# A change to a kernel

A Trainium2 kernel in Tile. Each change is traced through the code before it is run; then its result is given, and at the end why.

## The inputs

From the reference program:

~~~python
D_MODEL = 1024
BATCH = 1
SEQ = 1024
DEPTH = 1
HEAD_DIM = 64
ROPE_THETA = 10000.0
EPS = 1e-6
ATTN_SCALE = HEAD_DIM ** -0.5
Q_BLOCK = 128
DSA_HEADS = 8
DSA_Q_RANK = 256
DSA_KV_RANK = 128
IDX_HEADS = 8
IDX_DIM = 64
IDX_SCALE = IDX_HEADS ** -0.5 * IDX_DIM ** -0.5
DSA_TOPK_MAX = 256
NSA_HEADS = 8
NSA_KV_HEADS = 2
NSA_GROUP = NSA_HEADS // NSA_KV_HEADS
CMP_BLOCK = 32
CMP_STRIDE = 16
SLC_BLOCK = 64
SLC_COUNT = 16
WINDOW = 512
FORCE_BONUS = 1e4
MIX_WIDTH = DSA_HEADS * HEAD_DIM + NSA_HEADS * HEAD_DIM
IN_SIZES = (DSA_Q_RANK, DSA_KV_RANK, IDX_DIM, IDX_HEADS,
            NSA_HEADS * HEAD_DIM, 3 * 2 * NSA_KV_HEADS * HEAD_DIM, NSA_HEADS * 3)
IN_WIDTH = sum(IN_SIZES)
MEM_LEN = 256
XATTN_HEADS = 4
XATTN_HEAD_DIM = 128
D_FF = 4 * D_MODEL
kernel_name = "hybrid_dsa_nsa_memory_block"
~~~

The reference program's inputs, by name, type and shape:

~~~text
x: float32 [1, 1024, 1024]
mem: float32 [1, 256, 1024]
norm1_g: float32 [1, 1024]
w_in: float32 [1, 1024, 1760]
dsa_cq_g: float32 [1, 256]
dsa_ckv_g: float32 [1, 128]
w_dsa_uq: float32 [1, 256, 512]
w_dsa_ukv: float32 [1, 128, 128]
w_idx_q: float32 [1, 256, 512]
idx_k_ln_g: float32 [1, 64]
idx_k_ln_b: float32 [1, 64]
dsa_qn_g: float32 [1, 64]
dsa_kn_g: float32 [1, 64]
nsa_cmp_pe: float32 [1, 2, 32, 64]
w_nsa_cmp: float32 [1, 2, 32, 64, 64]
nsa_qn_g: float32 [1, 64]
nsa_kn_g: float32 [1, 3, 64]
w_out: float32 [1, 1024, 1024]
norm2_g: float32 [1, 1024]
mem_norm_g: float32 [1, 1024]
w_xq: float32 [1, 1024, 512]
w_xk: float32 [1, 1024, 512]
w_xv: float32 [1, 1024, 512]
xq_norm_g: float32 [1, 128]
xk_norm_g: float32 [1, 128]
w_xo: float32 [1, 512, 1024]
norm3_g: float32 [1, 1024]
w_ff_in: float32 [1, 1024, 4096]
w_ff_out: float32 [1, 4096, 1024]
~~~

## The kernel

This version passes the check below. Parts that the changes do not touch are left out, as marked.

~~~python
import math
from contextlib import ExitStack
import numpy as np
import concourse.bass as bass
import concourse.tile as tile
from concourse import mybir
F32 = mybir.dt.float32
F32R = mybir.dt.float32r
BF16 = mybir.dt.bfloat16
U32 = mybir.dt.uint32
I32 = mybir.dt.int32
I16 = mybir.dt.int16
U16 = mybir.dt.uint16
AF = mybir.ActivationFunctionType
ALU = mybir.AluOpType
AX = mybir.AxisListType
PSUM = bass.MemoryType.PSUM
DRAM = bass.MemoryType.DRAM
P = 128
L = 1024
DM = 1024
NT = L // P
BLOCKS = ((0, 2), (2, 3), (5, 3))
EPS = 1e-6
NEG = -1e30
TOPK = 256
IDX_SCALE = 8 ** -0.5 * 64 ** -0.5
XSCALE = 128 ** -0.5
NCMP = 63
KG = 2
NS = 8
RINGS = {
    "p1": {"x4": 4, "relu": 2, "wraw": 3, "whi": 5, "wlo": 4, "c8": 2, "c4": 2, "kraw": 8, "pc": 2},
    "dn": {"x4": 2, "b4": 3, "h": 8, "relu": 2, "wraw": 3, "whi": 6, "wlo": 5},
    "d2": {"x4": 2, "b4": 3, "h": 8, "relu": 2, "wraw": 3, "whi": 6, "wlo": 6},
}
PSUMS = {"p1": {"D": 4, "M": 4}, "main": {"S": 2, "PT": 2, "PV": 1, "D": 2, "M": 1}}
TAGS = {"p1": ("D", "M"), "dn": ("D", "M"), "d2": ("S", "PT")}
PLAN_HEAD = ("ag", "av")
PLAN_MAIN = ("ag",)
PLAN_TAIL = ("ag", "av", "ag")
SLC, WIN, DSA, IDX = 0, 2, 4, 5
_INS = ["x", "mem", "norm1_g", "w_in", "dsa_cq_g", "dsa_ckv_g", "w_dsa_uq", "w_dsa_ukv", "w_idx_q", "idx_k_ln_g",
        "idx_k_ln_b", "dsa_qn_g", "dsa_kn_g", "nsa_cmp_pe", "w_nsa_cmp", "nsa_qn_g", "nsa_kn_g", "w_out", "norm2_g",
        "mem_norm_g", "w_xq", "w_xk", "w_xv", "xq_norm_g", "xk_norm_g", "w_xo", "norm3_g", "w_ff_in", "w_ff_out"]
def shape_constants():
# ... lines 47 to 57 left out
    window[:, :128] = np.where(i[None, :] > i[:, None], 0.0, NEG)
    tt = np.arange(L).reshape(NT, P)
    n = np.arange(64)
    cm = np.where((n[None, None, :] * 16 + 31 <= tt[:, :, None]) & (n < NCMP), 0.0, NEG).astype(np.float32)
    return {
        "c_ident": np.eye(P, dtype=np.float32),
        "c_cos": np.ascontiguousarray(c2.reshape(NT, P, 64).transpose(1, 0, 2)),
        "c_sin": np.ascontiguousarray(s2.reshape(NT, P, 64).transpose(1, 0, 2)),
        "c_ccos": np.concatenate([c2[end], c2[end]], 0),
        "c_csin": np.concatenate([s2[end], s2[end]], 0),
        "c_causal": causal,
        "c_window": window,
        "c_cmask": np.ascontiguousarray(cm.transpose(1, 0, 2)),
    }
TC_ARGS = {"schedule_with_timeline_sim": True}
T_ATT = (40.0, 170.0, 260.0)
T_MEM, T_DENSE, SPLIT1, HEAD = 25.0, 110.0, 200.0, 80.0
def drain(gen):
    for _ in gen:
        pass
def merge(a, b):
    (ga, ta), (gb, tb) = a, b
    da = db = 0.0
    la = lb = True
    while la or lb:
        if la and (not lb or da * tb <= db * ta):
            w = next(ga, None)
            la = w is not None
            da += w or 0.0
        else:
            w = next(gb, None)
            lb = w is not None
            db += w or 0.0
def chain(*gens):
    for x in gens:
        yield from x
def alternate(*streams):
    streams = list(streams)
    i = 0
    while streams:
        i %= len(streams)
        w = next(streams[i], None)
        if w is None:
            streams.pop(i)
        else:
            i += 1
            yield w
def take(gen, amount):
    done = 0.0
    while done < amount:
        w = next(gen, None)
        if w is None:
            return
        done += w
        yield w
def build(nc, tc, I, C, out):
    v, s, g, te = nc.vector, nc.scalar, nc.gpsimd, nc.tensor
    ctx = ExitStack()
    W = {n: I[n][0] for n in I}
    cst = ctx.enter_context(tc.tile_pool(name="cst", bufs=1))
    dr = ctx.enter_context(tc.tile_pool(name="dr", bufs=1, space=DRAM))
    psum = {"pool": None, "n": None}
    at_pool = tc.tile_pool(name="at", bufs=1, side="right", reuse_waits="tile")
    at = at_pool.__enter__()
    p1_pool, p1_psum = tc.tile_pool(name="p1", bufs=1, reuse_waits="tile"), tc.tile_pool(name="ps1", bufs=1, space=PSUM)
    p1 = p1_pool.__enter__()
    psum.update(pool=p1_psum.__enter__(), n=PSUMS["p1"])
    def pst(tag, shape):
        return psum["pool"].tile(shape, F32, tag=tag, name="ps" + tag, bufs=psum["n"][tag])
    def ring(pool, tag, shape, dt=F32):
        n = RINGS[pool.name if isinstance(pool.name, str) else "dn"][tag]
        return pool.tile(shape, dt, tag=tag, name=tag, bufs=n)
    def row(ap):
        return ap[None, :]
    def const(name, shape, pool=cst):
        t = pool.tile(shape, F32, tag=name, name=name)
        nc.sync.dma_start(t, C[name])
        return t
    def const16(name, shape):
        t = at.tile(shape, BF16, tag=name, name=name)
        f = ring(p1, "x4", shape)
        nc.sync.dma_start(f, C[name])
        v.tensor_copy(t, f)
        return t
    def bcast(name, src, w):
        t = cst.tile([P, w], F32, tag=name, name=name)
        nc.sync.dma_start(t, src.to_broadcast([P, w]))
        return t
    def swap(x):
        return halves(x)[..., ::-1, :]
    def halves(x):
        if len(x.shape) == 2:
            return x.rearrange("p (j i) -> p j i", j=2)
        return x.rearrange("p h (j i) -> p h j i", j=2)
    def mm(o, a, b, start, stop):
        te.matmul(o, a, b, start=start, stop=stop)
    def small(pool, tag, w, dt=F32, bufs=2, p=P):
        return pool.tile([p, w], dt, tag=tag, name=tag, bufs=bufs)
    ident = const("c_ident", [P, P])
    mhalf = cst.tile([P, 1], F32, tag="mhalf", name="mhalf")
    v.memset(mhalf, -0.5)
    def rsqrt_of(pool, ss, n, w, tag):
        ms = small(pool, tag + "ms", w)
        v.tensor_scalar(ms, ss, 1.0 / n, EPS, op0=ALU.mult, op1=ALU.add)
        r = small(pool, tag + "r", w)
        g.tensor_tensor(r, ms, mhalf[:, 0:1].to_broadcast([P, w]), op=ALU.pow)
        return r
    def split_ps(src, hi, lo):
        s.activation(hi, src, AF.Copy)
        v.tensor_tensor(lo, src, hi, op=ALU.subtract)
    plan = {"i": 0, "w": PLAN_MAIN}
    def split_w(raw, hi, lo):
        h, l = plan["w"][plan["i"] % len(plan["w"])]
        plan["i"] += 1
        if h == "a":
            s.activation(hi, raw, AF.Copy)
        elif h == "v":
            v.tensor_copy(hi, raw)
        else:
            g.tensor_scalar(hi, raw, 1.0, 1.0, op0=ALU.mult, op1=ALU.mult)
        (v if l == "v" else g).tensor_tensor(lo, raw, hi, op=ALU.subtract)
    def load_w(pool, shape, *srcs):
        raw = ring(pool, "wraw", shape)
        for dst, src in srcs:
            nc.sync.dma_start(dst(raw), src)
        hi, lo = ring(pool, "whi", shape, F32R), ring(pool, "wlo", shape, F32R)
        split_w(raw, hi, lo)
        return hi, lo
    def to_T(pool, x_t, hi, lo, nk):
        for c in range(0, nk, 4):
            m = min(4, nk - c)
            pt = pst(TAGS[pool.name][1], [P, m, P])
            for j in range(m):
                te.transpose(pt[:, j, :], x_t[:, (c + j) * P:(c + j + 1) * P], ident)
            split_ps(pt, hi[:, c:c + m, :], lo[:, c:c + m, :])
    def norm_T(pool, x_t, gb, hi, lo):
        ss = small(pool, "nss", 1)
        xn = ring(pool, "x4", [P, DM])
        s.activation(xn, x_t, AF.Square, accum_out=ss)
        r = rsqrt_of(pool, ss, DM, 1, "n")
        v.scalar_tensor_tensor(xn, x_t, r[:, 0:1], gb, op0=ALU.mult, op1=ALU.mult)
        to_T(pool, xn, hi, lo, DM // P)
    def gemm(pool, xhi, xlo, nk, nt, wsrc, chunks, consume):
        for ci, parts in enumerate(chunks):
            w = sum(n for _, n in parts)
# ... lines 203 to 222 left out
    def xT(pool, nt):
        xh = pool.tile([P, DM // P, nt * P], F32R, tag="xh", name="xh")
        xl = pool.tile([P, DM // P, nt * P], F32R, tag="xl", name="xl")
        return (xh, xl, lambda t, k: xh[:, k, t * P:(t + 1) * P], lambda t, k: xl[:, k, t * P:(t + 1) * P],
                lambda t: (xh[:, :, t * P:(t + 1) * P], xl[:, :, t * P:(t + 1) * P]))
    def gain(pool, src, tag="x4"):
        gb = ring(pool, tag, [P, DM])
        nc.sync.dma_start(gb, row(src).to_broadcast([P, DM]))
        return gb
    cos = const("c_cos", [P, NT, 64], at)
    sin = const("c_sin", [P, NT, 64], at)
    qg = at.tile([P, 3, 64], F32, tag="qg", name="qg")
# ... lines 235 to 237 left out
    qgs = at.tile([P, 3, 64], F32, tag="qgs", name="qgs")
# ... lines 239 to 242 left out
    cmask = const16("c_cmask", [P, NT, 64])
    qraw = [[[dr.tile([P, 4, 256], F32, tag=f"q{k}{t}{c}", name=f"q{k}{t}{c}") for c in range(2)] for t in range(2)]
            for k in range(3)]
    oT_dr = [[dr.tile([P, P], F32, tag=f"o{t}{c}", name=f"o{t}{c}") for c in range(8)] for t in range(NT)]
    KX = [[dr.tile([P, 2, 256], F32R, tag=f"KX{a}{c}", name=f"KX{a}{c}") for c in range(2)] for a in range(2)]
    VX = [[dr.tile([P, 2, 256], F32R, tag=f"VX{a}{c}", name=f"VX{a}{c}") for c in range(2)] for a in range(2)]
    xo_dr = [dr.tile([P, 512], F32, tag=f"xo{t}", name=f"xo{t}") for t in range(NT)]
    def project(pool, pe, st):
# ... lines 251 to 261 left out
        KT = []
# ... lines 263 to 276 left out
        def stage_q(k, c, t, pt):
            if t % 4 == 0:
                qst[:] = [ring(pool, "x4", [P, 4, 256])]
            s.activation(qst[0][:, t % 4, :], pt, AF.Copy)
            if t % 4 == 3:
                nc.sync.dma_start(qraw[k][t // 4][c], qst[0])
        def consume(ci, t, pt):
            T = t0 + t
# ... lines 285 to 316 left out
            if ci in (5, 6):
                b = ci - 5
                V = st["V"][b]
                s.activation(kraw[t][:, 2 * b:2 * b + 2, :], pt[:, :128].rearrange("p (a d) -> p a d", d=64), AF.Copy)
                split_ps(pt[:, 128:256].rearrange("p (a d) -> p a d", d=64), V[:, T, :, 0, :], V[:, T, :, 1, :])
        def w_in(chunks, first):
            return gemm(pool, xhf, xlf, DM // P, nt, W["w_in"], chunks,
                        lambda ci, t, pt: consume(ci + first, t, pt))
# ... lines 325 to 330 left out
        def consume_kv(ci, t, pt):
            s.activation(kraw[t][:, DSA, :], pt[:, :64], AF.Copy)
            split_ps(pt[:, 64:128], st["Vd"][:, t0 + t, 0, :], st["Vd"][:, t0 + t, 1, :])
        yield from gemm(pool, lambda t, k: ckv[0][:, t, :], lambda t, k: ckv[1][:, t, :], 1, nt,
                        W["w_dsa_ukv"], [[(0, 128)]], consume_kv)
        def k_prep():
            for t in range(nt):
                T = t0 + t
# ... lines 339 to 366 left out
    def compress(pool, KT, pe, st, ctab):
        nm = NT * 8
        wc = W["w_nsa_cmp"].rearrange("k l d e -> k d l e")
        for kv in range(2):
# ... lines 371 to 393 left out
            cT = small(pool, "cT", P, p=64).rearrange("p (a n) -> p a n", a=2)
            s.activation(cT, cp[0:64], AF.Identity, bias=cb[:, 1:2])
            c1 = ring(pool, "relu", [P, 2, nm])[0:64]
            s.activation(c1, cp[64:128], AF.Copy)
            v.tensor_tensor(cT[:, :, 0:nm - 1], cT[:, :, 0:nm - 1], c1[:, :, 1:nm], op=ALU.add)
            p2 = pst("M", [P, P])
            if kv == 0:
                te.transpose(p2[:, 0:64], cT.rearrange("p a n -> p (a n)"), ident[0:64, 0:64])
                ta = ring(pool, "relu", [P, 6, 64])
                ss = small(pool, "kcss", 1)
                s.activation(ta[:, 0, :], p2[:, 0:64], AF.Copy)
                s.activation(ta[:, 1, :], p2[:, 0:64], AF.Square, accum_out=ss)
                r = rsqrt_of(pool, ss, 64, 1, "kc")
                v.tensor_tensor(ta[:, 1, :], ta[:, 0, :], ctab[:, 0, :], op=ALU.mult)
                v.tensor_tensor(halves(ta[:, 2, :]), swap(ta[:, 0, :]), halves(ctab[:, 1, :]), op=ALU.mult)
                v.tensor_tensor(ta[:, 1, :], ta[:, 1, :], ta[:, 2, :], op=ALU.add)
                kcd = ta[:, 4:6, :]
                v.tensor_scalar(kcd, ta[:, 1:2, :].to_broadcast([P, 2, 64]), r[:, 0:1], None, op0=ALU.mult)
                p3 = pst("M", [P, 2, 64])
                te.transpose(p3.rearrange("p a n -> p (a n)"), kcd.rearrange("p a n -> p (a n)"), ident)
                Kc = st["Kc"]
                s.activation(Kc, p3, AF.Copy)
                v.tensor_tensor(Kc[64:128], p3[64:128], Kc[64:128], op=ALU.subtract)
            else:
                Vc = st["Vc"]
                for gg in range(2):
                    te.transpose(p2[0:64, gg * 64:(gg + 1) * 64], cT[:, gg, :], ident[0:64, 0:64])
                split_ps(p2[0:64, :].rearrange("p (a d) -> p a d", a=2), Vc[:, :, 0, :], Vc[:, :, 1, :])
            yield 1.0
    def q_prep(aw, t, kind, hg):
        q = small(aw, "qin", 256).rearrange("p (h d) -> p h d", d=64)
        nc.sync.dma_start(q, qraw[kind][t // 4][hg][:, t % 4, :].rearrange("p (h d) -> p h d", d=64))
        ta = small(aw, "qta", 256, bufs=1).rearrange("p (h d) -> p h d", d=64)
        tb = small(aw, "qtb", 256, bufs=1).rearrange("p (h d) -> p h d", d=64)
        scl = None
        if kind == 2:
            A, B = cos[:, t, :], sin[:, t, :]
        else:
            tab = small(aw, "qtab", 128).rearrange("p (a d) -> p a d", d=64)
            g.tensor_tensor(tab[:, 0, :], cos[:, t, :], qg[:, kind, :], op=ALU.mult)
            g.tensor_tensor(tab[:, 1, :], sin[:, t, :], qgs[:, kind, :], op=ALU.mult)
            A, B = tab[:, 0, :], tab[:, 1, :]
            s.activation(ta, q, AF.Square)
            ss = small(aw, "qss", 4)
            v.tensor_reduce(ss, ta, axis=AX.X, op=ALU.add)
            r = rsqrt_of(aw, ss, 64, 4, "q")
            scl = small(aw, "qscl", 8, bufs=3).rearrange("p (a h) -> p a h", a=2)
            v.tensor_scalar(scl[:, 0, :], r, 0.125, None, op0=ALU.mult)
            v.tensor_scalar(scl[:, 1, :], r, -0.125, None, op0=ALU.mult)
        g.tensor_tensor(ta, q, A[:, None, :].to_broadcast([P, 4, 64]), op=ALU.mult)
        v.tensor_tensor(halves(tb), swap(q), halves(B)[:, None, :, :].to_broadcast([P, 4, 2, 32]), op=ALU.mult)
        qd = small(aw, "qd", 512, bufs=1).rearrange("p (h b d) -> p h b d", h=4, b=2)
        v.tensor_tensor(qd, ta[:, :, None, :].to_broadcast([P, 4, 2, 64]),
                        tb[:, :, None, :].to_broadcast([P, 4, 2, 64]), op=ALU.add)
        qh = aw.tile([P, 4, P], F32R, tag="qh", name="qh", bufs=2)
        ql = aw.tile([P, 4, P], F32R, tag="ql", name="ql", bufs=2)
        p2 = pst("PT", [P, 4, P])
        for h in range(4):
            te.transpose(p2[:, h, :], qd[:, h, :, :].rearrange("p b d -> p (b d)"), ident)
        split_ps(p2, qh, ql)
        return qh, ql, scl
    def chunks_of(n):
        if n <= 4:
            return [(0, n)]
        a = (n + 1) // 2
        return [(0, a), (a, n - a)]
    def index_mask(aw, st, t):
        Wd = (t + 1) * P
        acc = small(aw, "isc", L, bufs=1)
        for hg in range(2):
            qh, ql, _ = q_prep(aw, t, 2, hg)
            for h in range(4):
                for c, n in chunks_of(t + 1):
                    sp = pst("S", [P, n * P])
                    mv = st["K"][:, IDX, c * P:(c + n) * P]
                    mm(sp, qh[:, h, :], mv, True, False)
                    mm(sp, ql[:, h, :], mv, False, True)
                    r = small(aw, "ph", 512)
                    s.activation(r[:, :n * P], sp, AF.Relu)
                    dst = acc[:, c * P:(c + n) * P]
                    w = st["wi"][:, t, hg * 4 + h:hg * 4 + h + 1]
                    if hg == 0 and h == 0:
                        v.tensor_scalar(dst, r[:, :n * P], w, None, op0=ALU.mult)
                    else:
                        v.scalar_tensor_tensor(dst, r[:, :n * P], w, dst, op0=ALU.mult, op1=ALU.add)
                yield 0.15 * (t + 1)
        sc = acc[:, :Wd]
        v.tensor_tensor(acc[:, t * P:Wd], acc[:, t * P:Wd], causal[:, 384:512], op=ALU.add)
        bits = sc.bitcast(I16).rearrange("p (n b) -> p n b", b=2)
        mask = small(aw, "dmask", L, BF16)[:, :Wd]
        sgn = mask.bitcast(I16)
# ... lines 485 to 491 left out
        v.memset(th, 32768.0)
        for half, src in enumerate((hi, lo)):
            c = th[:, half:half + 1]
            if half == 1:
                v.tensor_scalar(mask, hi, th[:, 0:1], None, op0=ALU.is_gt, op1=ALU.add, accum_out=cnt)
                v.tensor_tensor(goal, goal, cnt, op=ALU.subtract)
                v.scalar_tensor_tensor(lo, hi, th[:, 0:1], lo, op0=ALU.is_equal, op1=ALU.mult)
            for b in range(15, -1, -1):
                v.tensor_scalar(mask, src, c, None, op0=ALU.is_ge, op1=ALU.add, accum_out=cnt)
                v.tensor_scalar(ok, cnt, goal[:, 0:1], float(1 << b), op0=ALU.is_ge, op1=ALU.mult)
                v.scalar_tensor_tensor(c, ok, 0.5 * (1 << b) * (1 if b else 0) - (1 << b), c, op0=ALU.add, op1=ALU.add)
                yield 0.1
        ti = small(aw, "tki", 2, U32)
        tm, tb = small(aw, "tkm", 1, I32), small(aw, "tkb", 1, U32)
        v.tensor_copy(ti, th)
        v.scalar_tensor_tensor(tb, ti[:, 0:1], 16, ti[:, 1:2], op0=ALU.logical_shift_left, op1=ALU.bitwise_or)
        v.tensor_scalar(tm, tb.bitcast(I32), 31, None, op0=ALU.arith_shift_right)
        v.tensor_scalar(tm, tm, -1, -2147483648, op0=ALU.bitwise_xor, op1=ALU.bitwise_or)
        v.tensor_tensor(tb, tb, tm.bitcast(U32), op=ALU.bitwise_xor)
        thf = tb.bitcast(F32)
        eq = hi.bitcast(BF16)
        v.tensor_scalar(mask, sc, thf, None, op0=ALU.is_gt, op1=ALU.add, accum_out=cnt)
        v.tensor_scalar(cnt, cnt, -1.0, float(TOPK), op0=ALU.mult, op1=ALU.add)
        v.tensor_scalar(eq, sc, thf, None, op0=ALU.is_equal)
        v.tensor_tensor_scan(sc, eq, eq, 0.0, op0=ALU.add, op1=ALU.bypass)
        v.scalar_tensor_tensor(eq, sc, cnt[:, 0:1], eq, op0=ALU.is_le, op1=ALU.mult)
        v.tensor_tensor(mask, mask, eq, op=ALU.add)
        v.tensor_scalar(mask, mask, 1.0, -NEG, op0=ALU.subtract, op1=ALU.mult)
        st["dm"][t] = mask
        yield 0.1
    def scores(aw, qh, ql, scl, K, kt0, nk, mask, ginv):
        ch = chunks_of(nk)
        nc_ = len(ch)
        sums = small(aw, "sums", 4).rearrange("p (h c) -> p h c", h=2)[:, :, :nc_]
        Ss = []
        for hh in range(2):
            row_ = []
            mx = small(aw, "mx", 2, bufs=4)
            for i, (c, n) in enumerate(ch):
                sp = pst("S", [P, n * P])
                mv = K(kt0 + c, kt0 + c + n)
                mm(sp, qh[hh], mv, True, False)
                mm(sp, ql[hh], mv, False, True)
                dst = small(aw, "S", 512, bufs=NS)[:, :n * P]
                m = mask(c, n)
                if m is None:
                    v.tensor_scalar(dst, sp, 1.0, None, op0=ALU.mult, op1=ALU.max, accum_out=mx[:, i:i + 1])
                else:
                    v.tensor_tensor_reduce(out=dst, in0=sp, in1=m, scale=1.0, scalar=-3e38,
                                           op0=ALU.add, op1=ALU.max, accum_out=mx[:, i:i + 1])
                row_.append((c, n, dst))
            nb = small(aw, "nb", 1, bufs=4)
            if nc_ == 2:
                v.scalar_tensor_tensor(nb, mx[:, 0:1], mx[:, 1:2], scl[1][hh], op0=ALU.max, op1=ALU.mult)
            else:
                v.tensor_tensor(nb, mx[:, 0:1], scl[1][hh], op=ALU.mult)
            for i, (c, n, Sv) in enumerate(row_):
                s.activation(Sv, Sv, AF.Exp, bias=nb[:, 0:1], scale=scl[0][hh], accum_out=sums[:, hh, i:i + 1])
            Ss.append(row_)
        tot = sums[:, :, 0]
        if nc_ == 2:
            tot = small(aw, "tot", 2)
            v.tensor_tensor(tot, sums[:, :, 0], sums[:, :, 1], op=ALU.add)
        rs = inverse(aw, tot, 2, ginv)
        for i in range(nc_):
            for hh in range(2):
                Sv = Ss[hh][i][2]
                g.tensor_scalar(Sv, Sv, rs[:, hh:hh + 1], 1.0, op0=ALU.mult, op1=ALU.mult)
        return Ss
    def inverse(aw, sums, n, ginv):
        rs = small(aw, "rs", n)
        if ginv is None:
            v.tensor_scalar(rs, sums, 1e-30, None, op0=ALU.max)
        else:
            v.scalar_tensor_tensor(rs, sums, 1e-30, ginv, op0=ALU.max, op1=ALU.mult)
        v.reciprocal(rs, rs)
        return rs
    def values(aw, pv, Ss, V, kt0, nk, first, last):
        for (c, n, S0), (_, _, S1) in zip(*Ss):
            for k in range(0, n, 2):
                kn = min(2, n - k)
                p2 = pst("PT", [P, kn, 2, P])
                for j in range(kn):
                    for hh, S in enumerate((S0, S1)):
                        te.transpose(p2[:, j, hh, :], S[:, (k + j) * P:(k + j + 1) * P], ident)
                ph = aw.tile([P, 2, 2, P], F32R, tag="ph", name="ph", bufs=2)[:, :kn]
                pl = aw.tile([P, 2, 2, P], F32R, tag="pl", name="pl", bufs=2)[:, :kn]
                split_ps(p2, ph, pl)
                for j in range(kn):
                    kt = c + k + j
                    vv = V(kt0 + kt)
                    mm(pv, vv, ph[:, j], first and kt == 0, False)
                    mm(pv, vv, pl[:, j], False, last and kt == nk - 1)
    def finish(aw, t, c, pv):
        tmp = small(aw, "otmp", 256, p=64, bufs=1).rearrange("p (h q) -> p h q", h=2)
        s.activation(tmp, pv[64:128], AF.Copy)
        oc = small(aw, "oc", P)
        for hh in range(2):
            v.tensor_tensor(oc[hh * 64:hh * 64 + 64], pv[0:64, hh, :], tmp[:, hh, :], op=ALU.add)
        nc.sync.dma_start(oT_dr[t][c], oc)
    def pair(qh, ql, scl, p):
        i = 2 * p
        return ([qh[:, i + a, :] for a in range(2)], [ql[:, i + a, :] for a in range(2)],
                [[scl[:, b, i + a:i + a + 1] for a in range(2)] for b in range(2)])
    def causal_mask(t):
        return lambda c, n: causal[:, 512 - n * P:] if c + n == t + 1 else None
    def ginv_of(st, t, h0, n, br):
        return st["gi"][:, t, :].rearrange("p (h b) -> p h b", b=3)[:, h0:h0 + n, br]
    def nsa(aw, st, t):
        kt0 = max(0, t - 4)
        def win_mask(c, n):
            if kt0 + c + n == t + 1:
                return causal[:, 512 - n * P:]
            return window[:, :n * P] if c == 0 and t >= 4 else None
        for hg in range(2):
            qh, ql, scl = q_prep(aw, t, 1, hg)
            vc = st["Vc"][:, hg, :, :].rearrange("p l d -> p (l d)")
            for p in range(2):
                a = pair(qh, ql, scl, p)
                hs = slice(2 * p, 2 * p + 2)
                sp = pst("S", [P, 2, 64])
                for h in range(2):
                    mm(sp[:, h, :], a[0][h], st["Kc"][:, hg, :], True, False)
                    mm(sp[:, h, :], a[1][h], st["Kc"][:, hg, :], False, True)
                S = small(aw, "cS", P).rearrange("p (h n) -> p h n", h=2)
                v.tensor_tensor(S, sp, cmask[:, t, None, :].to_broadcast([P, 2, 64]), op=ALU.add)
                mx = small(aw, "cmx", 2)
                v.tensor_reduce(mx, S, axis=AX.X, op=ALU.max)
                v.scalar_tensor_tensor(mx, mx, -1e29, scl[:, 1, hs], op0=ALU.max, op1=ALU.mult)
                sums = small(aw, "csum", 2)
                for h in range(2):
                    s.activation(S[:, h, :], S[:, h, :], AF.Exp, bias=mx[:, h:h + 1],
                                 scale=a[2][0][h], accum_out=sums[:, h:h + 1])
                rs = inverse(aw, sums, 2, ginv_of(st, t, hg * 4 + 2 * p, 2, 0))
                g.tensor_tensor(S, S, rs[:, :, None].to_broadcast([P, 2, 64]), op=ALU.mult)
                p2 = pst("PT", [64, 2, P])
                for h in range(2):
                    te.transpose(p2[:, h, :], S[:, h, :], ident)
                ph = aw.tile([P, 2, P], F32R, tag="ph", name="cph", bufs=2)[0:64]
                pl = aw.tile([P, 2, P], F32R, tag="pl", name="cpl", bufs=2)[0:64]
                split_ps(p2, ph, pl)
                pv = pst("PV", [P, 2, P])
                mm(pv, vc, ph, True, False)
                mm(pv, vc, pl, False, False)
                yield 1.2
                for b, (kt, mk) in enumerate(((0, causal_mask(t)), (kt0, win_mask))):
                    nk = t + 1 - kt
                    Ss = scores(aw, *a, lambda c, e: st["K"][:, 2 * b + hg, c * P:e * P], kt, nk, mk,
                                ginv_of(st, t, hg * 4 + 2 * p, 2, b + 1))
                    yield 0.25 * nk
                    values(aw, pv, Ss, lambda k: st["V"][b][:, k, hg, :, :].rearrange("p l d -> p (l d)"),
                           kt, nk, False, b == 1)
                    yield 0.45 * nk
                finish(aw, t, 4 + hg * 2 + p, pv)
    def dsa(aw, st, t):
        mk = causal_mask(t)
        if t >= 2:
            mk = lambda c, n: st["dm"][t][:, c * P:(c + n) * P]
        for hg in range(2):
            qh, ql, scl = q_prep(aw, t, 0, hg)
            yield 1.0
            for p in range(2):
                pv = pst("PV", [P, 2, P])
                Ss = scores(aw, *pair(qh, ql, scl, p), lambda c, e: st["K"][:, DSA, c * P:e * P], 0, t + 1, mk, None)
                yield 0.25 * (t + 1)
                values(aw, pv, Ss, lambda k: st["Vd"][:, k, :, :].rearrange("p l d -> p (l d)"), 0, t + 1, True, True)
                finish(aw, t, hg * 2 + p, pv)
                yield 0.45 * (t + 1)
    def attention(aw, st, tiles):
        ready = tiles[-1] + 1
        for t in tiles:
            main = [nsa(aw, st, t)] + ([dsa(aw, st, t)] if t < 2 or t in st["dm"] else [])
            nxt = [index_mask(aw, st, u) for u in (t, t + 1) if 2 <= u < ready and u not in st["ix"]]
            st["ix"].update(u for u in (t, t + 1) if u < ready)
            yield from alternate(chain(*main), chain(*nxt))
            if len(main) == 1:
                yield from dsa(aw, st, t)
    def memory(pool):
        gbm = gain(pool, W["mem_norm_g"])
        xkg = ring(pool, "h", [P, P])
        nc.sync.dma_start(xkg, row(W["xk_norm_g"]).to_broadcast([P, P]))
        xh, xl, xhf, xlf, xt_of = xT(pool, 2)
        for t in range(2):
            x_t = ring(pool, "b4", [P, DM])
            nc.sync.dma_start(x_t, I["mem"][0, t * P:(t + 1) * P, :])
            norm_T(pool, x_t, gbm, *xt_of(t))
            yield 1.0
        def consume_v(ci, t, pt):
            hl = ring(pool, "h", [P, 2, 256], F32R)
            split_ps(pt, hl[:, 0, :], hl[:, 1, :])
            for a in range(2):
                g.dma_start(VX[a][ci][:, t, :], hl[:, a, :])
        def consume_k(ci, t, pt):
            raw = ring(pool, "relu", [P, 2, P])
            s.activation(raw, pt.rearrange("p (h d) -> p h d", d=P), AF.Copy)
            sq = ring(pool, "relu", [P, 2, P])
            s.activation(sq, raw, AF.Square)
            ss = small(pool, "xkss", 2)
            v.tensor_reduce(ss, sq, axis=AX.X, op=ALU.add)
            r = rsqrt_of(pool, ss, P, 2, "xk")
            for h in range(2):
                v.scalar_tensor_tensor(raw[:, h, :], raw[:, h, :], r[:, h:h + 1], xkg, op0=ALU.mult, op1=ALU.mult)
            hl = ring(pool, "h", [P, 2, 2, P], F32R)
            to_T(pool, raw.rearrange("p h d -> p (h d)"), hl[:, 0], hl[:, 1], 2)
            for a in range(2):
                g.dma_start(KX[a][ci][:, :, t * P:(t + 1) * P], hl[:, a])
        for name, consume in (("w_xk", consume_k), ("w_xv", consume_v)):
            yield from gemm(pool, xhf, xlf, DM // P, 2, W[name], [[(0, 256)], [(256, 256)]], consume)
    def dense(pool, blk):
        t0, nt = BLOCKS[blk]
        xh, xl, xhf, xlf, xt_of = xT(pool, nt)
        for t in range(nt):
            o = ring(pool, "x4", [P, 8, P])
            for c in range(8):
                nc.sync.dma_start(o[:, c, :], oT_dr[t0 + t][c])
            hi, lo = xt_of(t)
            g.tensor_scalar(hi, o, 1.0, 1.0, op0=ALU.mult, op1=ALU.mult)
            v.tensor_tensor(lo, o, hi, op=ALU.subtract)
        x2 = [ring(pool, "b4", [P, DM]) for t in range(nt)]
        for t in range(nt):
            nc.sync.dma_start(x2[t], I["x"][0, (t0 + t) * P:(t0 + t + 1) * P, :])
        def add_to(ci, t, pt):
            dst = x2[t][:, ci * 256:(ci + 1) * 256]
            v.tensor_tensor(dst, pt, dst, op=ALU.add)
        four = [[(c * 256, 256)] for c in range(4)]
        yield from gemm(pool, xhf, xlf, 8, nt, W["w_out"], four, add_to)
        gb2 = gain(pool, W["norm2_g"])
        for t in range(nt):
# ... lines 720 to 782 left out
        for f4 in range(8):
# ... lines 784 to 807 left out
            for c in range(4):
                gr = []
                for k0 in range(0, 4, KG):
                    r0 = (f4 * 4 + k0) * P
                    hi, lo = load_w(pool, [P, KG, 256], (lambda r: r, W["w_ff_out"][r0:r0 + KG * P, c * 256:(c + 1) * 256]
                                                         .rearrange("(k p) n -> p k n", p=P)))
                    gr += [(hi[:, k, :], lo[:, k, :]) for k in range(KG)]
                for t in range(nt):
                    pt = pst(TAGS[pool.name][0], [P, 256])
                    ts_ = slice(t * P, (t + 1) * P)
                    for f in range(4):
                        hh, hl = hs[f]
                        wh, wl = gr[f]
                        mm(pt, hh[:, ts_], wh, f == 0, False)
                        mm(pt, hh[:, ts_], wl, False, False)
                        mm(pt, hl[:, ts_], wh, False, f == 3)
                    add_to(c, t, pt)
                    if f4 == 7:
# ... lines 826 to 828 left out
    def pe_stack():
        pe = at.tile([P, 2, 32], F32R, tag="pe", name="pe")
        pe2 = ring(p1, "relu", [P, 2, 2, 64])
        for j in range(2):
            nc.sync.dma_start(pe2[0:32, :, j, :], W["nsa_cmp_pe"].rearrange("k l d -> l k d"))
        pp = pst("M", [P, 2, 32])
        for kv in range(2):
            te.transpose(pp[:, kv, :], pe2[0:32, kv, :, :].rearrange("p a d -> p (a d)"), ident[0:32, 0:32])
        s.activation(pe, pp, AF.Copy)
        v.tensor_tensor(pe[64:128], pp[64:128], pe[64:128], op=ALU.subtract)
        return pe
    st = {
        "K": at.tile([P, 6, L], F32R, tag="K", name="K"),
        "V": [at.tile([P, NT, 2, 2, 64], F32R, tag=f"V{b}", name=f"V{b}") for b in range(2)],
        "Vd": at.tile([P, NT, 2, 64], F32R, tag="Vd", name="Vd"),
        "Kc": at.tile([P, 2, 64], F32R, tag="Kc", name="Kc"),
        "Vc": at.tile([64, 2, 2, 64], F32R, tag="Vc", name="Vc"),
        "wi": at.tile([P, NT, 8], F32, tag="wi", name="wi"),
        "gi": at.tile([P, NT, 24], F32, tag="gi", name="gi"),
        "dm": {},
        "ix": set(),
    }
    pe = pe_stack()
    plan["w"] = PLAN_HEAD
    drain(project(p1, pe, st))
    plan["w"] = PLAN_MAIN
    p1_psum.__exit__(None, None, None)
    p1_pool.__exit__(None, None, None)
    psum.update(pool=ctx.enter_context(tc.tile_pool(name="ps", bufs=1, reuse_waits="tile", space=PSUM)), n=PSUMS["main"])
    aw_pool = tc.tile_pool(name="aw", bufs=1, side="right", reuse_waits="tile")
    dn_pool = tc.tile_pool(name="dn", bufs=1, reuse_waits="tile")
    dn = dn_pool.__enter__()
    aw = aw_pool.__enter__()
    d = [dense(dn, 0), dense(dn, 1)]
    merge((attention(aw, st, range(0, 2)), T_ATT[0]), (memory(dn), T_MEM))
    merge((attention(aw, st, range(2, 5)), T_ATT[1]), (d[0], 2 * T_DENSE))
    merge((attention(aw, st, range(5, 8)), T_ATT[2]), (take(d[1], SPLIT1), SPLIT1))
    aw_pool.__exit__(None, None, None)
    at_pool.__exit__(None, None, None)
    d2_pool = tc.tile_pool(name="d2", bufs=1, side="right", reuse_waits="tile")
    plan["w"] = PLAN_TAIL
    last = dense(d2_pool.__enter__(), 2)
    merge((d[1], 3 * T_DENSE - SPLIT1), (take(last, HEAD), HEAD))
    dn_pool.__exit__(None, None, None)
    drain(last)
    d2_pool.__exit__(None, None, None)
    ctx.close()
def kernel(**inputs):
    import concourse.bacc as bacc
    from concourse.bass_utils import run_bass_kernel_spmd
    nc = bacc.Bacc("TRN2", target_bir_lowering=False, num_devices=1)
    arrays, I, C = {}, {}, {}
    for name in _INS:
        a = np.ascontiguousarray(inputs[name])
        arrays[f"in_{name}_dram"] = a
        I[name] = nc.dram_tensor(f"in_{name}_dram", a.shape, mybir.dt.from_np(a.dtype), kind="ExternalInput").ap()
    for name, a in shape_constants().items():
        a = np.ascontiguousarray(a)
        arrays[f"in_{name}_dram"] = a
        C[name] = nc.dram_tensor(f"in_{name}_dram", a.shape, mybir.dt.from_np(a.dtype), kind="ExternalInput").ap()
    out = nc.dram_tensor("out_0_dram", (1, L, DM), F32, kind="ExternalOutput").ap()
    with tile.TileContext(nc, **TC_ARGS) as tc:
        build(nc, tc, I, C, out)
    r = run_bass_kernel_spmd(nc, [arrays], core_ids=[0])
    return r.results[0]["out_0_dram"]
~~~

## The check

Each version is built for the chip and then run in the instruction-level simulator with its race detector on. The run must end, and the outputs must be finite and agree with the reference within bounds. A version can fail by a data race, a semaphore race, a deadlock, NaN or inf, wrong values, a read of memory that it has not written, or a refusal by the build. The simulator fills memory that was never written with NaN and refuses most reads of bytes that still belong to an earlier tile. Tile gives a tile its slot at its first write; tiles of one tag take their slots in the order in which the code first writes them, while other ready work may be reordered; a deadlock over slots is found when the kernel is built.

## Change 1, to the kernel above

~~~diff
--- before.py
+++ after.py
@@ -31,7 +31,7 @@
 NS = 8
 RINGS = {
     "p1": {"x4": 4, "relu": 2, "wraw": 3, "whi": 5, "wlo": 4, "c8": 2, "c4": 2, "kraw": 8, "pc": 2},
-    "dn": {"x4": 2, "b4": 3, "h": 8, "relu": 2, "wraw": 3, "whi": 6, "wlo": 5},
+    "dn": {"x4": 2, "b4": 3, "h": 8, "relu": 2, "wraw": 2, "whi": 4, "wlo": 4},
     "d2": {"x4": 2, "b4": 3, "h": 8, "relu": 2, "wraw": 3, "whi": 6, "wlo": 6},
 }
 PSUMS = {"p1": {"D": 4, "M": 4}, "main": {"S": 2, "PT": 2, "PV": 1, "D": 2, "M": 1}}
@@ -75,8 +75,7 @@
 def drain(gen):
     for _ in gen:
         pass
-def merge(a, b):
-    (ga, ta), (gb, tb) = a, b
+def beside(ga, ta, gb, tb):
     da = db = 0.0
     la = lb = True
     while la or lb:
@@ -88,6 +87,10 @@
             w = next(gb, None)
             lb = w is not None
             db += w or 0.0
+        if w is not None:
+            yield w
+def merge(a, b):
+    drain(beside(*a, *b))
 def chain(*gens):
     for x in gens:
         yield from x
@@ -445,8 +448,9 @@
         qd = small(aw, "qd", 512, bufs=1).rearrange("p (h b d) -> p h b d", h=4, b=2)
         v.tensor_tensor(qd, ta[:, :, None, :].to_broadcast([P, 4, 2, 64]),
                         tb[:, :, None, :].to_broadcast([P, 4, 2, 64]), op=ALU.add)
-        qh = aw.tile([P, 4, P], F32R, tag="qh", name="qh", bufs=2)
-        ql = aw.tile([P, 4, P], F32R, tag="ql", name="ql", bufs=2)
+        own = ("iqh", "iql", 1) if kind == 2 else ("qh", "ql", 2)
+        qh = aw.tile([P, 4, P], F32R, tag=own[0], name=own[0], bufs=own[2])
+        ql = aw.tile([P, 4, P], F32R, tag=own[1], name=own[1], bufs=own[2])
         p2 = pst("PT", [P, 4, P])
         for h in range(4):
             te.transpose(p2[:, h, :], qd[:, h, :, :].rearrange("p b d -> p (b d)"), ident)
@@ -468,7 +472,7 @@
                     mv = st["K"][:, IDX, c * P:(c + n) * P]
                     mm(sp, qh[:, h, :], mv, True, False)
                     mm(sp, ql[:, h, :], mv, False, True)
-                    r = small(aw, "ph", 512)
+                    r = small(aw, "ir", 512)
                     s.activation(r[:, :n * P], sp, AF.Relu)
                     dst = acc[:, c * P:(c + n) * P]
                     w = st["wi"][:, t, hg * 4 + h:hg * 4 + h + 1]
@@ -583,7 +587,7 @@
                     mm(pv, vv, ph[:, j], first and kt == 0, False)
                     mm(pv, vv, pl[:, j], False, last and kt == nk - 1)
     def finish(aw, t, c, pv):
-        tmp = small(aw, "otmp", 256, p=64, bufs=1).rearrange("p (h q) -> p h q", h=2)
+        tmp = small(aw, "qtb", 256, bufs=1)[0:64].rearrange("p (h q) -> p h q", h=2)
         s.activation(tmp, pv[64:128], AF.Copy)
         oc = small(aw, "oc", P)
         for hh in range(2):
@@ -603,69 +607,118 @@
             if kt0 + c + n == t + 1:
                 return causal[:, 512 - n * P:]
             return window[:, :n * P] if c == 0 and t >= 4 else None
+        def cmp_scores(q, hg, p):
+            a = pair(*q, p)
+            hs = slice(2 * p, 2 * p + 2)
+            sp = pst("S", [P, 2, 64])
+            for h in range(2):
+                mm(sp[:, h, :], a[0][h], st["Kc"][:, hg, :], True, False)
+                mm(sp[:, h, :], a[1][h], st["Kc"][:, hg, :], False, True)
+            S = small(aw, "cS", P).rearrange("p (h n) -> p h n", h=2)
+            v.tensor_tensor(S, sp, cmask[:, t, None, :].to_broadcast([P, 2, 64]), op=ALU.add)
+            mx = small(aw, "cmx", 2)
+            v.tensor_reduce(mx, S, axis=AX.X, op=ALU.max)
+            v.scalar_tensor_tensor(mx, mx, -1e29, q[2][:, 1, hs], op0=ALU.max, op1=ALU.mult)
+            sums = small(aw, "csum", 2)
+            for h in range(2):
+                s.activation(S[:, h, :], S[:, h, :], AF.Exp, bias=mx[:, h:h + 1],
+                             scale=a[2][0][h], accum_out=sums[:, h:h + 1])
+            rs = inverse(aw, sums, 2, ginv_of(st, t, hg * 4 + 2 * p, 2, 0))
+            g.tensor_tensor(S, S, rs[:, :, None].to_broadcast([P, 2, 64]), op=ALU.mult)
+            return S
+        def cmp_values(pv, hg, S):
+            p2 = pst("PT", [64, 2, P])
+            for h in range(2):
+                te.transpose(p2[:, h, :], S[:, h, :], ident)
+            ph = aw.tile([P, 2, P], F32R, tag="ph", name="cph", bufs=2)[0:64]
+            pl = aw.tile([P, 2, P], F32R, tag="pl", name="cpl", bufs=2)[0:64]
+            split_ps(p2, ph, pl)
+            vc = st["Vc"][:, hg, :, :].rearrange("p l d -> p (l d)")
+            mm(pv, vc, ph, True, False)
+            mm(pv, vc, pl, False, False)
         for hg in range(2):
-            qh, ql, scl = q_prep(aw, t, 1, hg)
-            vc = st["Vc"][:, hg, :, :].rearrange("p l d -> p (l d)")
+            units = []
             for p in range(2):
-                a = pair(qh, ql, scl, p)
-                hs = slice(2 * p, 2 * p + 2)
-                sp = pst("S", [P, 2, 64])
-                for h in range(2):
-                    mm(sp[:, h, :], a[0][h], st["Kc"][:, hg, :], True, False)
-                    mm(sp[:, h, :], a[1][h], st["Kc"][:, hg, :], False, True)
-                S = small(aw, "cS", P).rearrange("p (h n) -> p h n", h=2)
-                v.tensor_tensor(S, sp, cmask[:, t, None, :].to_broadcast([P, 2, 64]), op=ALU.add)
-                mx = small(aw, "cmx", 2)
-                v.tensor_reduce(mx, S, axis=AX.X, op=ALU.max)
-                v.scalar_tensor_tensor(mx, mx, -1e29, scl[:, 1, hs], op0=ALU.max, op1=ALU.mult)
-                sums = small(aw, "csum", 2)
-                for h in range(2):
-                    s.activation(S[:, h, :], S[:, h, :], AF.Exp, bias=mx[:, h:h + 1],
-                                 scale=a[2][0][h], accum_out=sums[:, h:h + 1])
-                rs = inverse(aw, sums, 2, ginv_of(st, t, hg * 4 + 2 * p, 2, 0))
-                g.tensor_tensor(S, S, rs[:, :, None].to_broadcast([P, 2, 64]), op=ALU.mult)
-                p2 = pst("PT", [64, 2, P])
-                for h in range(2):
-                    te.transpose(p2[:, h, :], S[:, h, :], ident)
-                ph = aw.tile([P, 2, P], F32R, tag="ph", name="cph", bufs=2)[0:64]
-                pl = aw.tile([P, 2, P], F32R, tag="pl", name="cpl", bufs=2)[0:64]
-                split_ps(p2, ph, pl)
-                pv = pst("PV", [P, 2, P])
-                mm(pv, vc, ph, True, False)
-                mm(pv, vc, pl, False, False)
-                yield 1.2
+                acc = []
+                def start(S, acc=acc, hg=hg):
+                    acc.append(pst("PV", [P, 2, P]))
+                    cmp_values(acc[0], hg, S)
+                units.append((0.3, lambda q, hg=hg, p=p: cmp_scores(q, hg, p), 0.9, start))
                 for b, (kt, mk) in enumerate(((0, causal_mask(t)), (kt0, win_mask))):
                     nk = t + 1 - kt
-                    Ss = scores(aw, *a, lambda c, e: st["K"][:, 2 * b + hg, c * P:e * P], kt, nk, mk,
-                                ginv_of(st, t, hg * 4 + 2 * p, 2, b + 1))
-                    yield 0.25 * nk
-                    values(aw, pv, Ss, lambda k: st["V"][b][:, k, hg, :, :].rearrange("p l d -> p (l d)"),
-                           kt, nk, False, b == 1)
-                    yield 0.45 * nk
-                finish(aw, t, 4 + hg * 2 + p, pv)
+                    def sc(q, b=b, kt=kt, mk=mk, nk=nk, hg=hg, p=p):
+                        return scores(aw, *pair(*q, p), lambda c, e: st["K"][:, 2 * b + hg, c * P:e * P], kt, nk, mk,
+                                      ginv_of(st, t, hg * 4 + 2 * p, 2, b + 1))
+                    def va(Ss, b=b, kt=kt, nk=nk, hg=hg, p=p, acc=acc):
+                        values(aw, acc[0], Ss, lambda k: st["V"][b][:, k, hg, :, :].rearrange("p l d -> p (l d)"),
+                               kt, nk, False, b == 1)
+                        if b == 1:
+                            finish(aw, t, 4 + hg * 2 + p, acc[0])
+                    units.append((0.25 * nk, sc, 0.45 * nk, va))
+            yield (lambda hg=hg: q_prep(aw, t, 1, hg)), units
     def dsa(aw, st, t):
-        mk = causal_mask(t)
-        if t >= 2:
-            mk = lambda c, n: st["dm"][t][:, c * P:(c + n) * P]
         for hg in range(2):
-            qh, ql, scl = q_prep(aw, t, 0, hg)
-            yield 1.0
+            units = []
             for p in range(2):
-                pv = pst("PV", [P, 2, P])
-                Ss = scores(aw, *pair(qh, ql, scl, p), lambda c, e: st["K"][:, DSA, c * P:e * P], 0, t + 1, mk, None)
-                yield 0.25 * (t + 1)
-                values(aw, pv, Ss, lambda k: st["Vd"][:, k, :, :].rearrange("p l d -> p (l d)"), 0, t + 1, True, True)
-                finish(aw, t, hg * 2 + p, pv)
-                yield 0.45 * (t + 1)
-    def attention(aw, st, tiles):
-        ready = tiles[-1] + 1
-        for t in tiles:
-            main = [nsa(aw, st, t)] + ([dsa(aw, st, t)] if t < 2 or t in st["dm"] else [])
-            nxt = [index_mask(aw, st, u) for u in (t, t + 1) if 2 <= u < ready and u not in st["ix"]]
-            st["ix"].update(u for u in (t, t + 1) if u < ready)
-            yield from alternate(chain(*main), chain(*nxt))
-            if len(main) == 1:
-                yield from dsa(aw, st, t)
+                def sc(q, p=p):
+                    mk = causal_mask(t)
+                    if t >= 2:
+                        mk = lambda c, n: st["dm"][t][:, c * P:(c + n) * P]
+                    return scores(aw, *pair(*q, p), lambda c, e: st["K"][:, DSA, c * P:e * P], 0, t + 1, mk, None)
+                def va(Ss, hg=hg, p=p):
+                    pv = pst("PV", [P, 2, P])
+                    values(aw, pv, Ss, lambda k: st["Vd"][:, k, :, :].rearrange("p l d -> p (l d)"), 0, t + 1, True, True)
+                    finish(aw, t, hg * 2 + p, pv)
+                units.append((0.25 * (t + 1), sc, 0.45 * (t + 1), va))
+            yield (lambda hg=hg: q_prep(aw, t, 0, hg)), units
+    def attention(aw, st):
+        groups = [(t, x) for t in range(NT) for x in chain(nsa(aw, st, t), dsa(aw, st, t))]
+        q = groups[0][1][0]()
+        late = None
+        for i, (t, (_, units)) in enumerate(groups):
+            nq = None
+            for j, (ws, sc, wv, va) in enumerate(units):
+                Ss = sc(q)
+                yield t, ws
+                if late is not None:
+                    late[1](late[2])
+                    yield t, late[0]
+                late = (wv, va, Ss)
+                if j == len(units) // 2 - 1 and i + 1 < len(groups):
+                    nq = groups[i + 1][1][0]()
+                    yield t, 0.7
+            q = nq
+        late[1](late[2])
+        yield NT, late[0]
+    def tile_work(t):
+        return 4 * (1.2 + 0.7 * (t + 1) + 0.7 * min(t + 1, 5)) + 4 * 0.7 * (t + 1) + 2.8
+    def attend(aw, st):
+        main = attention(aw, st)
+        held = []
+        def of_tile(t):
+            while True:
+                x = held.pop() if held else next(main, None)
+                if x is None:
+                    return
+                if x[0] > t:
+                    held.append(x)
+                    return
+                yield x[1]
+        for t in range(NT):
+            side = index_mask(aw, st, t + 1) if 2 <= t + 1 < NT else iter(())
+            for w in beside(of_tile(t), tile_work(t), side, 8 * 0.15 * (t + 2) + 3.4):
+                yield t, w
+        for x in main:
+            yield x
+    def until(gen, t, held):
+        while True:
+            x = held.pop() if held else next(gen, None)
+            if x is None:
+                return
+            if x[0] > t:
+                held.append(x)
+                return
+            yield x[1]
     def memory(pool):
         gbm = gain(pool, W["mem_norm_g"])
         xkg = ring(pool, "h", [P, P])
@@ -860,9 +913,10 @@
     dn = dn_pool.__enter__()
     aw = aw_pool.__enter__()
     d = [dense(dn, 0), dense(dn, 1)]
-    merge((attention(aw, st, range(0, 2)), T_ATT[0]), (memory(dn), T_MEM))
-    merge((attention(aw, st, range(2, 5)), T_ATT[1]), (d[0], 2 * T_DENSE))
-    merge((attention(aw, st, range(5, 8)), T_ATT[2]), (take(d[1], SPLIT1), SPLIT1))
+    att, held = attend(aw, st), []
+    merge((until(att, 1, held), T_ATT[0]), (memory(dn), T_MEM))
+    merge((until(att, 4, held), T_ATT[1]), (d[0], 2 * T_DENSE))
+    merge((until(att, NT, held), T_ATT[2]), (take(d[1], SPLIT1), SPLIT1))
     aw_pool.__exit__(None, None, None)
     at_pool.__exit__(None, None, None)
     d2_pool = tc.tile_pool(name="d2", bufs=1, side="right", reuse_waits="tile")
~~~

### Trace

1. The hunks in order.
 - `RINGS["dn"]`: `wraw` 3→2, `whi` 6→4, `wlo` 5→4.
 - `merge` becomes `drain(beside(*a, *b))`. `beside` is a generator with the same weight rule.
 - `q_prep`: kind 2 writes tags `iqh`/`iql` (one slot each) instead of `qh`/`ql`.
 - `index_mask`: the relu tile moves from tag `ph` to `ir`.
 - `finish`: `tmp` moves from `otmp` to tag `qtb` (one slot, 128 partitions, used as `[0:64]`).
 - `nsa` and `dsa` now yield groups of units (score part, value part). PSUM tags S, PT and PV are touched as before.
 - `attention` runs one unit's scores before the previous unit's values. `attend`, `until`, `of_tile` and `tile_work` are new.
 - The driver: three `merge` calls use `until(att, 1)`, `until(att, 4)` and `until(att, NT)`, beside `memory`, `d[0]` and `d[1]`.

2. Ring depths. Does any consumer keep more than 4 `whi` or `wlo` tiles live? In `load_w`, `raw` lives only until `split_w`, so two slots suffice. The printed `w_ff_out` loop holds `4/KG = 2` pairs. `gemm` is left out, but in `p1` it runs with `wlo` 4. The `w_ff_in` part of `dense` is left out, so its live count cannot be formed here.

3. Space. Each slot of `[P, 2, 256]` in 4 bytes is 2048 bytes. `dn` gives back 1 + 2 + 1 slots, 8192 bytes. `aw` gains `iqh` 2048, `iql` 2048 and `ir` 2 × 2048, and loses `otmp` 1024: net 7168. The sum falls.

4. `iqh` with one slot. In `index_mask`, hg=0 issues all its matmuls on `qh`/`ql` before hg=1 calls `q_prep`. At most one tile is live per tag, and only one `index_mask` runs at a time because `beside` drains the side stream for each t. The `for h in range(4):` loop, standing before the next `q_prep`, closes this.

5. `qtb` shared by `q_prep` and `finish`. Within one `q_prep` call `tb` is written and then last read by the add into `qd`. Within one `finish` call `tmp` is written and read by the two adds. No yield lies inside either function, so the lifetimes never nest. The copy still takes `pv[64:128]` into partitions 0 to 63, and the add's PSUM and SBUF inputs both start at partition 0. Only one input is from PSUM, which the Trainium skill's PSUM page demands of a VectorE instruction.

6. Skewed scores: S (SBUF) has `NS = 8`. At t=7, `chunks_of(8)` gives (0,4),(4,4), so one unit holds 2 heads × 2 chunks = 4 tiles. Two units live make 8. The third unit's scores come after `late[1](late[2])` has read the first unit's 4. Eight equals the depth, so no unit waits on a later reader.

7. PV with one slot. The order for p=0 of nsa is: scores cmp, scores b0, `start` (PV allocated), scores b1, values b0, scores cmp of p=1, values b1 with `finish`, scores b0 of p=1, `start` of p=1. PV is taken only inside value parts, which stay sequential. The PV lifetimes do not overlap.

8. `qh`, `ql`, `qscl`. The next group's `q_prep` runs at j=2 of 6 or j=0 of 2, so the current and next groups are live: 2 of `qh` slots 2, 2 of `qscl` slots 3. The late value parts take `Ss` only, already scaled by `rs` inside `scores`.

9. Masks. Does `st["dm"][t]` exist when dsa's scores for t run? `attend` at t−1 drains `index_mask(t)` before moving on. The item pulled early for tile t is an nsa compressed score, which uses `cmask` only. For t=2 the mask is made at t=1. `mk` is built inside `sc`, so the lookup is late enough.

10. Now the handover to `dense`. Which value parts have been issued when `until(att, 1, held)` stops? The last group of tile 1 is dsa with hg=1 and two units. At j=1: `Ss = sc(q)`, `yield 1, ws`; then the late values of p=0, `yield 1`; then `late` is set to p=1's values. The next group is tile 2's first nsa group: its j=0 runs `sc(q)` and does `yield t, ws` with t=2 and weight 0.3, *before* `late[1](late[2])`. `of_tile(1)` sees 2 > 1, puts the item in its `held` and returns.

11. `attend` then finishes `index_mask(2)`, enters t=2 and pops that held item, yielding `(2, 0.3)`. `until(att, 1, held)` sees 2 > 1, holds it and returns. The values of dsa tile 1, hg=1, p=1 are still pending. Their `finish(aw, t, hg * 2 + p, pv)` is the only printed writer of `oT_dr[1][3]`.

12. The second `merge`: ta=170, tb=220. At zero, `until` goes first and pops the held item: no new code runs, da=0.3. Then da·tb = 66 against db·ta = 0, so `d[0]` advances from its start. `BLOCKS[0] = (0, 2)`, so before any yield `dense` runs `nc.sync.dma_start(o[:, c, :], oT_dr[t0 + t][c])` for t=0,1 and c=0..7, including `oT_dr[1][3]`. The pending `finish` is emitted only on a later step of `until`.

13. Could Tile put the write first? Dependencies follow the order in which the code issues accesses, so the later DMA is a write after that read, and the read has no earlier writer. `oT_dr[1][3]` is a DRAM tile with its own tag, and nothing else printed writes it. The read meets bytes never written, or a tile with no slot yet. In the old code `attention` was exhausted for tiles 0 and 1 before `d[0]` began.

14. The same happens at the second boundary. `until(att, 4, held)` stops before the last values of tile 4, and `d[1]` (`BLOCKS[1] = (2, 3)`) reads `oT_dr[4][3]`. The tail is safe: `late[1](late[2])` runs after the loop and is tagged `NT`, which `until(att, NT, held)` accepts.

15. Weighing. The read of `oT_dr[1][3]` before its only write is fixed by the generator order on every schedule, and comes before any uncertain point such as step 2. It should surface as a read of never-written memory. A less likely form is the NaN that such bytes carry onwards. The forecast is failure by an unwritten read.

Verdict before the run: it reads memory that it has not written, or goes out of bounds (chance of passing: 3 in 100).

### Result

The version produced NaN or inf.

~~~text
NonfiniteError: o13_120 has 16384 nan elements, 100%
~~~

## Trying a fix

Steps 11 and 12 found this: o13_120 is the DRAM tile `oT_dr[1][3]`, and 16384 is its 128 × 128 elements. The item after a new tile's first scores must carry the pending unit's tile, which mends step 14's boundary too and keeps the skew.

~~~diff
--- before.py
+++ after.py
@@ -680,9 +680,9 @@
             for j, (ws, sc, wv, va) in enumerate(units):
                 Ss = sc(q)
-                yield t, ws
+                yield (t if late is None else late[3]), ws
                 if late is not None:
                     late[1](late[2])
                     yield t, late[0]
-                late = (wv, va, Ss)
+                late = (wv, va, Ss, t)
                 if j == len(units) // 2 - 1 and i + 1 < len(groups):
                     nq = groups[i + 1][1][0]()
~~~

After tile 2's first scores the item now says 1, so `until(att, 1, held)` goes on and issues the pending `finish`; the item after it says 2 and stops there. Tile 4 ends likewise. Those early scores use only `cmask` and `Kc`, and no tile is added or kept longer. The order of attention's own units stays, so slot counts stand. The remaining risk is the smaller `dn` rings against left-out lines, likely four pairs live. Chance of passing: 88 in 100.

The patched version passed the check.

The pass confirms that moving the tag cures the fault, and the lines that differ leave the skew in place; the patched version was not run on a chip. Tile 1's and tile 4's last values are no longer issued beside the `dense` generator that reads them; tile 4's are still issued beside `d[0]`. "Those early scores use only `cmask` and `Kc`" is false: they also read `qh`, `ql`, `scl` and `st["gi"]`. "Likely four pairs live" guesses at left-out lines. Nothing printed needs the same mend.

## Why change 1 failed

The rule is that Tile takes dependencies in the order in which the code issues accesses, so a write issued after a read cannot feed it. The statement of the check adds that memory never written holds NaN. Before the change, `attention` was exhausted for its range before `d[0]` began.

A chip would be harmed: by the code's order the DMA loads whatever DRAM held.

The trace in hindsight. The trace found the right cause; it ranked the form of the symptom wrongly. Steps 10 to 13 decided it.

Step 15 expected that the fault "should surface as a read of never-written memory" and called NaN less likely; the result was NaN. The result also settles step 13's doubt about "a tile with no slot yet": no such stop was reported.

Step 14's second boundary follows from the same code but the message does not report it; in the patched version the same tag covers it. Step 14's tail is safe, but not because `until(att, NT, held)` accepts the item: `of_tile(7)` holds the item tagged `NT` and it never reaches `until`, while `late[1](late[2])` has already run before that yield. Step 2 rested on left-out lines of `gemm` and `dense`; the patched version keeps those ring depths and passes. Step 15 is wrong that the read comes before any uncertain point such as step 2: `memory(dn)` already runs `gemm` on the smaller `dn` rings in the first `merge`, and a deadlock over slots would be found when the kernel is built, before any run.

To carry over. When a generator is skewed so that a unit's write is issued one turn late, check that the code issues every pending write that a consumer generator reads before that consumer begins. Where a tag ends the phase, as here, one way is to let it follow the pending write and not the unit just started.
